# A change to a kernel

A Trainium2 kernel in raw Bass. Each change is traced through the code before it is run; then its result is given, and at the end why.

## The inputs

From the reference program:

~~~python
D_MODEL = 1024
BATCH = 1
SEQ = 512
DEPTH = 2
GRID_W = 64
CTX_LEN = 256
HEAD_DIM = 64
MIX_HALF = D_MODEL // 2
N_MOD = 9
D_FF = ((8 * D_MODEL // 3 + 127) // 128) * 128
EPS = 1e-6
ROPE_THETA = 10000.0
NEG = -1e30
N_EVEN = (DEPTH + 1) // 2
N_ODD = DEPTH // 2
A_HEADS = MIX_HALF // HEAD_DIM
A_KV_HEADS = A_HEADS // 4
WINDOW = 128
A_BLOCK = 128
A_W = A_HEADS * HEAD_DIM
A_KV = A_KV_HEADS * HEAD_DIM
B_GROUPS = MIX_HALF // HEAD_DIM
B_CHUNK = 128
B_W = B_GROUPS * HEAD_DIM
EVEN_SPLIT = [A_W, A_W + A_KV, A_W + 2 * A_KV, A_W + 2 * A_KV + B_W]
EVEN_IN = A_W + 2 * A_KV + 2 * B_W
EVEN_MIX = A_W + B_W
POOL_WINDOWS = (2, 4, 8, 16)
C_GROUPS = len(POOL_WINDOWS)
C_W = MIX_HALF
C_GROUP_W = C_W // C_GROUPS
D_HEADS = MIX_HALF // HEAD_DIM
D_W = D_HEADS * HEAD_DIM
NA_ROWS = 8
NA_COLS = 16
ODD_SPLIT = [C_W, C_W + D_W, C_W + 2 * D_W]
ODD_IN = C_W + 3 * D_W
ODD_MIX = C_W + D_W
DEPTH_2 = 1
HEAD_DIM_2 = 128
DN_HEADS = D_MODEL // 256
CONV_WIDTH = 4
CHUNK = 64
def setup_inputs(seed=0):
    out = dict(first_inputs(seed))
    for name, value in second_inputs(seed + 1).items():
        if name != "x":
            out[name + "_2"] = value
    return out
def setup_inputs(seed=0):
    import zlib
    import numpy as np
    out = dict(_drawn_inputs(seed))
    spreads = {}
    factors = {'ctx': 2.836,
     'a_q_gain': 8.0,
     'a_k_gain': 8.0,
     'a_sink': 8.0,
     'b_v_gain': 7.67,
     'b_bias': 3.44,
     'c_scale': 2.851,
     'd_q_gain': 8.0,
     'd_k_gain': 8.0,
     'd_rpb': 8.0,
     'norm_w_2': 5.685,
     'dn_dt_bias_2': 8.0,
     'dn_norm_w_2': 8.0,
     'q_norm_w_2': 8.0,
     'k_norm_w_2': 8.0}
    for name, (base, spread) in spreads.items():
        noise = np.random.default_rng([zlib.crc32(name.encode()), seed]).standard_normal(out[name].shape)
        drawn = base * np.exp(spread * noise) if base else spread * noise
        out[name] = jnp.asarray(drawn.astype(out[name].dtype))
    for name, factor in factors.items():
        out[name] = (out[name] * factor).astype(out[name].dtype)
    return out
~~~

## The kernel

This version passes the check below. Parts that the changes do not touch are left out, as marked.

~~~python
import concourse.bass as bass
from concourse import mybir
import math
import numpy as np
from contextlib import ExitStack
P = 128
D = 1024
KD = D // P
TX, TC = 512, 256
T = TX + TC
TZ = T + 2
ZROW = T + 64
# ... lines 13 to 24 left out
UNIT = WMAX // 2
UNITS = 7
HF = TX - P
# ... lines 28 to 44 left out
        self.name, self.tiles, self.chunks, self.mode = name, tiles, chunks, mode
# ... lines 46 to 62 left out
        self.first = k == 0 and stage.name.endswith("up0")
        self.made = (3, 4, 2) if k == 1 and stage.name.endswith("up0") else (0, 1, 2)
        self.order = (0, 1, 2, 3, 4, 6, 5) if self.first else tuple(range(UNITS))
def plan():
    stages = []
    for f in range(4):
        for i, (_, pairs) in enumerate(PARTS[f]):
# ... lines 70 to 79 left out
    second = [Stage("dn_in", 12, KD, "x"), Stage("dn_z", 4, KD, "x"), Stage("gates_dn", 8, KD, "x")]
# ... lines 81 to 86 left out
def stream(stages):
    ada = Stage("ada", ADA_START, 2, "own_x")
    tiles, mods = [], {}
# ... lines 90 to 101 left out
    for _ in range(ADA_START):
# ... lines 103 to 113 left out
def build(nc, t):
    f32, f32r = mybir.dt.float32, mybir.dt.float32r
    ALU, ACT, AX = mybir.AluOpType, mybir.ActivationFunctionType, mybir.AxisListType
    STAGES = plan()
    ST = {s.name: s for s in STAGES}
    TILES, ADA, MODS = stream(STAGES)
    PROD, NTILES = TILES[ADA_START:], len(TILES)
    ctx = ExitStack()
    with ctx:
        place = {"at": (nc.sbuf_base + 63) // 64 * 64}
# ... lines 124 to 127 left out
        def sb(name, at, shape, dt=f32):
            return nc.alloc_sbuf_tensor_at(name, [P] + list(shape), dt, offset=at)
# ... lines 130 to 136 left out
        FM_AT = region(words(5, UNIT))
        R_SIZE = 24 * words(T)
        R_AT = region(R_SIZE)
        SCR_AT = region(words(4, T))
# ... lines 141 to 153 left out
        ident = small("ident", [P])
# ... lines 155 to 162 left out
        ZQ_AT = region(words(4, P))
# ... lines 164 to 169 left out
        nmx = small("nmx", [4])
# ... lines 171 to 176 left out
        psum = ctx.enter_context(nc.psum_tensor("psum", [P, 4096], f32))
# ... lines 178 to 196 left out
        assert behind_last + words(D + ROW) <= hid_at and behind + words(D + ROW) <= R_AT + words(23, T)
        assert ZL_AT == ZH_AT + words(KD, ZROW)
        fgate = sb("fgate", SCR_AT, [2, FW])
        fup = sb("fup", SCR_AT + words(2, ROW), [2, FW])
        assert 4 * ROW <= 3 * T
        s_u = sb("s_u", SCR_AT + words(3, T), [FW])
        xin = sb("xin", ZH_AT, [6, D])
        adaw = sb("adaw", R_AT, [12, 1024])
        xsq = sb("xsq", SCR_AT, [2, D])
        rf = sb("rf", R_AT + words(23, T), [T])
        ev = sb("ev", R_AT, [15, T])
        e2 = R_AT + words(15, T)
# ... lines 209 to 214 left out
        assert e3 + words(6, 512) <= R_AT + words(23, T)
        epart = sb("epart", e3 + words(2, TX), [TX])
        esq = sb("esq", e3 + words(3, TX), [2, T])
# ... lines 218 to 227 stand in the diff
        er = sb("er", SCR_AT + words(4, 640) + words(3, P), [108])
        nsinks = sb("nsinks", SCR_AT + words(4, 640) + words(3, P) + words(112), [8])
        assert 4 * 640 + 3 * P + 120 <= 4 * T
        ox = sb("ox", R_AT, [8, TX])
        okv = sb("okv", R_AT + words(8, TX), [8, T])
        pcnt = sb("pcnt", R_AT + words(8, TX) + words(5, T), [4, TX])
        o2 = R_AT + words(8, TX) + words(8, T)
# ... lines 235 to 245 left out
        assert o3 + words(3, PADP) + words(4, P) + words(80) <= R_AT + words(23, T)
        assert 2 * 512 <= 3 * PADP
        od_s = sb("od_s", SCR_AT, [3, 512])
        osq = sb("osq", SCR_AT + words(2, T), [2, T])
        DW = TX + 4
        dn = sb("dn", R_AT, [12, DW])
# ... lines 252 to 298 left out
        def S(name):
            if name not in made:
                made[name] = ctx.enter_context(nc.semaphore(name))
            return made[name]
        raw_loaded = [S(f"raw_loaded{c}") if c % 2 == 0 else S(f"ada_loaded{c}") for c in range(2 * NRAW)]
        w_hi, w_lo, tile_done, drained = S("w_hi"), S("w_lo"), S("tile_done"), S("drained")
# ... lines 305 to 314 left out
        DUOS = []
        READS, COPIES = [0], [0]
        for tile in PROD:
            if isinstance(tile, Pair):
# ... lines 319 to 322 left out
                tile.waits = [[] for _ in range(UNITS)]
                if tile.first:
                    tile.banks, tile.sums_free = {0: 4, 1: 3, 2: 2, 3: 5, 4: 6, 6: 7, 5: 4}, banks.pop(0)
                    assert banks.pop(1) == tile.sums_free
                    tile.waits[5].append((snapped, copied + 1))
                    free = {2: (f_read, read + 1), 3: (f_read, read + 2), 5: (f_read, read + 3), 6: (f_read, read + 5),
                            7: (f_read, read + 6), 4: (f_gate, 3 * s + 2)}
                else:
                    a, b, c = (2, 3, 1) if odd else (4, 5, 0)
                    tile.banks = {0: a, 1: b, 2: a, 3: b, 4: a, 6: a, 5: c}
                    for step, sem, count in ((2, snapped, copied + 1), (3, snapped, copied + 2), (4, snapped, copied + 3),
                                             (6, f_read, read + 2)):
                        tile.waits[step].append((sem, count))
                    free = {a: (f_read, read + 4), b: (f_read, read + 1), c: (f_read, read + 3)}
                for step, bank in sorted(tile.banks.items()):
                    if bank in banks:
                        tile.waits[step].append(banks.pop(bank))
# ... lines 340 to 358 left out
            if tile.n in DR:
                last_in[slot] = (drained, DR[tile.n])
# ... lines 361 to 374 left out
        class Load:
# ... lines 376 to 383 left out
            def lo(self, a=0, b=None):
# ... lines 385 to 414 left out
        SPLITS, OWN, SUMS_AT = {}, {}, {}
# ... lines 416 to 430 left out
        for at in [(PROD[0].n, 0), (PROD[1].n, 0)]:
# ... lines 432 to 453 left out
        for n, beside in MODS.items():
# ... lines 455 to 461 left out
        def all_drained(stage):
            return DR[stage.n[-1]]
# ... lines 464 to 556 left out
        def chunk_products(stage, n, q, xh, xl):
            at = TILES[n].slot * stage.pitch
            hi, lo = hi_of(n), lo_of(n)
# ... lines 560 to 596 left out
        def act_tiles(act, stage, use=None):
# ... lines 598 to 742 left out
        EVEN, ODD, GROUPS = (5, UNITS + 1), (0, 3), ((5, 7), (2, 5), (0, 2))
# ... lines 744 to 749 left out
        def z_forms(act, k, c):
            raw_form, scale = forms(c // 2)[0], norm_scale(k)
            first, second = (EVEN, ODD)[c % 2]
# ... lines 753 to 756 left out
        def z_shifts(pool, k, c):
            layer, kind = NORM_SHIFT[k]
            raw_form = forms(c // 2)[0]
            first, second = (EVEN, ODD)[c % 2]
# ... lines 761 to 840 left out
        def norm_logs(act, k):
            act.wait_ge(n_sum, k + 1)
            at = norm_first(k)
            nc.scalar.activation(rf[:, at:T], psum[:, NPS[k] + at:NPS[k] + T], ACT.Ln,
                                 bias=eps_c[:, 0:1], scale=1.0 / D).then_inc(n_sd, 1)
# ... lines 846 to 855 left out
        def beside(pe, k, q):
# ... lines 857 to 876 left out
        def norm_act(act, k, tokens, scale, bias):
            act.wait_ge(n_sum, k + 1)
            nc.scalar.activation(ncol[:, 0:tokens // P], psum[:, NSUM:NSUM + tokens // P], ACT.Sqrt,
                                 bias=eps_c[:, 0:1], scale=1.0 / D).then_inc(n_sd, 1)
            act.wait_ge(mod_done, MOD_OF_NORM[k])
            for c in range(KD):
                act.wait_ge(n_t, c + 1)
                nc.scalar.activation(scr[:, c % 2, 0:tokens], scr[:, c % 2, 0:tokens], ACT.Identity,
                                     bias=bias(c, 0), scale=scale(c, 0)).then_inc(n_zf, 1)
# ... lines 886 to 963 left out
        def formed_act(act, f, up, pairs):
            for k, n in enumerate(up.n):
# ... lines 966 to 999 left out
                nc.scalar.activation(fgate[:, 1, 0:HF], fgate[:, 1, 0:HF], ACT.Silu,
                                     bias=fgate[:, 1, HF:HF + 1]).then_inc(f_silu, 1)
# ... lines 1002 to 1006 left out
                nc.scalar.activation(fgate[:, 0, TC:HF], fgate[:, 0, TC:HF], ACT.Silu,
                                     bias=fgate[:, 0, HF:HF + 1]).then_inc(silu_done, 1)
# ... lines 1009 to 1017 left out
        def formed_dve(dve, f, up, pairs):
            late = []
            for k, n in enumerate(up.n):
# ... lines 1021 to 1056 left out
                else:
                    own = [4, 5, 6] if OWN[n] or before.first else [2, 3, 4, 5, 6]
# ... lines 1059 to 1171 left out
        def ffn_act(act, f):
# ... lines 1173 to 1175 left out
            for up, down, pairs in ffn_parts(f):
                def silu(n, j):
# ... lines 1178 to 1186 left out
                    else:
                        act.wait_ge(gate_scaled, pairs + j // 2 + 1)
                        for g, _, _, a in up.parts:
                            part = to[:, a:a + (TX, TC)[g]]
                            last = nc.scalar.activation(part, part, ACT.Silu,
                                                        bias=gshift[:, j // 2 % 2, g:g + 1])
# ... lines 1193 to 1254 left out
        def link(eng, name, ins):
            chain[name] = chain.get(name, 0) + 1
            ins.then_inc(S(name + "_chain"), 1)
            eng.wait_ge(S(name + "_chain"), chain[name])
# ... lines 1259 to 1490 left out
        def head_roots(act, gr):
            act.wait_ge(hn_mm, gr.items[-1].k + 1)
            nc.scalar.activation(gr.rr[:, 0, 0:gr.total], psum[:, gr.sums:gr.sums + gr.total], ACT.Sqrt,
                                 bias=eps_c[:, 0:1], scale=gr.mean).then_inc(hn_sd, 1)
# ... lines 1495 to 1524 left out
        at_qk, at_s, at_e, at_p, at_t, at_pc, at_pv, at_o = [S("att_" + x) for x in
            ("scores", "scores_read", "exp", "probs", "transposed", "probs_t", "pv", "out")]
        O0, PT0 = 3072, 2048
        class Unit:
            def __init__(self, keys, segs, vals, out, s, pt):
                self.keys, self.segs, self.vals, self.out, self.s, self.pt = keys, segs, vals, out, s, pt
            def scores(self, c, w):
                return psum[:, 1024 + c:1024 + c + w]
            def probs(self, c, w):
                return self.s[:, self.i % 2, c:c + w]
# ... lines 1535 to 1545 left out
        def att_pe(pe, name, fill):
            us = units[name]
            for i in range(len(us) + 2):
                if i < len(us):
                    u = us[i]
                    if i >= 1:
                        pe.wait_ge(at_s, u.u)
                    for q, k, c, w in u.keys:
                        last = nc.tensor.matmul(u.scores(c, w), q, k, start=True, stop=True)
                    last.then_inc(at_qk, 1)
                if 1 <= i < len(us) + 1:
                    u = us[i - 1]
                    pe.wait_ge(at_p, u.u + 1)
                    if u.i >= 1:
                        pe.wait_ge(at_pc, u.u)
# ... lines 1561 to 1563 left out
                    last.then_inc(at_t, 1)
                if i > 1:
                    u = us[i - 2]
                    pe.wait_ge(at_pc, u.u + 1)
                    if u.i >= 1:
                        pe.wait_ge(at_o, u.u)
# ... lines 1570 to 1572 left out
                    last.then_inc(at_pv, 1)
                fill(att_fills(name)[i])
        def att_act(act, name, fill):
            us = units[name]
            for i in range(len(us) + 2):
                if 1 <= i < len(us) + 1:
                    u = us[i - 1]
                    act.wait_ge(at_t, u.u + 1)
                    if u.i >= 2:
                        act.wait_ge(at_pv, u.u - 1)
                    nc.scalar.activation(u.pt[:, u.u % 2, 0:len(u.vals) * P],
                                         psum[:, PT0:PT0 + len(u.vals) * P], ACT.Copy).then_inc(at_pc, 1)
                if i < len(us):
                    u = us[i]
                    w, k = len(u.vals) * P, u.u % 4
                    act.wait_ge(at_s, u.u + 1)
                    nc.scalar.activation(u.probs(0, w), u.probs(0, w), ACT.Exp, bias=nmx[:, k:k + 1],
                                         accum_out=rsum[:, k:k + 1]).then_inc(at_e, 1)
                fill(att_fills(name)[i])
        def att_dve(dve, name, fill, settle):
            us = units[name]
            def scale_scores(u):
                w, k = len(u.vals) * P, u.u % 4
                dve.wait_ge(at_qk, u.u + 1)
                if u.i > 1:
                    dve.wait_ge(at_t, u.u - 1)
# ... lines 1599 to 1602 left out
                link(dve, "dve", nc.vector.reduce_max(nmx[:, k:k + 1], u.probs(0, w), AX.X))
                nc.vector.tensor_scalar(nmx[:, k:k + 1], nmx[:, k:k + 1], -1.0, None, ALU.mult).then_inc(at_s, 1)
            def divide(u):
                w, k = len(u.vals) * P, u.u % 4
                dve.wait_ge(at_e, u.u + 1)
                link(dve, "dve", nc.vector.reciprocal(rinv[:, k:k + 1], rsum[:, k:k + 1]))
                nc.vector.tensor_scalar(u.probs(0, w), u.probs(0, w), rinv[:, k:k + 1], None,
                                        ALU.mult).then_inc(at_p, 1)
            for i in range(len(us) + 2):
# ... lines 1612 to 1615 left out
                if i < len(us):
                    divide(us[i])
                if i > 1:
                    u = us[i - 2]
                    dve.wait_ge(at_pv, u.u + 1)
                    nc.vector.tensor_copy(u.out, u.output()).then_inc(at_o, 1)
        ev_loaded, ev_mask_in = consts, S("masks_loaded")
        EV_IN = 16 * len(const_loads) + 48
        EQ, EU, EO = ST["ev_qkv"], ST["ev_uv"], ST["ev_out"]
        e_sq, e_sum, e_root, e_r, e_spr, e_kn, e_rot, e_part, e_rope = [S("ev_" + x) for x in
            ("sq", "sum", "root", "r", "spread", "k_normed", "rotated", "rot_parts", "roped")]
# ... lines 1627 to 1638 stand in the diff
            def __init__(self, *stages):
                self.units = [(s, k, q) for s in stages for k in range(s.tiles) for q in range(s.chunks)]
                self.at, self.late = 0, []
# ... lines 1642 to 1652 left out
        def even_pool(pool):
            pool.wait_ge(tile_done, done(EQ.n[0] - 1))
            pool.dma_start(ropea[:], t["c_ropea"]).then_inc(ev_loaded, 16)
            pool.dma_start(wst[:], t["wst"]).then_inc(ev_loaded, 16)
# ... lines 1657 to 1702 stand in the diff
        DRAIN, CUBE, TANH, GELU = at(-3, 0), at(-2, 1), at(-2, 2), at(-1, 3)
        VV_SQUARE, VV_GAIN, VV_SUM = [{i: k for i, k in x.items() if k < 4} for x in (at(-1, 3), at(0, 4), at(1, 5))]
        VV_ROOT = 15
        VV_STEPS = {16 + a: a for a in range(6)}
        MIX_STEPS = {34 + s: s for s in range(12)}
        CAT_ROWS = [QROW, QROW + 1, QROW + 2, UROW, UROW + 1, UROW + 2, UROW + 3, QROW + 3]
# ... lines 1709 to 1715 stand in the diff
                last = token_sums(c, sq[:, a * P:(a + 1) * P], pick)
            last.then_inc(sem, 1)
        def qk_sums(pe, i):
            pe.wait_ge(e_sq, i + 1)
            if i:
                pe.wait_ge(e_root, i)
            if i < 2:
                item_sums(pe, KROW + i, 6 * i, sel64[:, 18:19], e_sum, esq[:, i % 2])
# ... lines 1724 to 1730 left out
        def qk_square(act, i):
            row = KROW + i if i < 2 else QROW + i - 2
            act.wait_ge(drained, DR[EQ.n[row]])
            if i >= 2:
                act.wait_ge(e_sum, i - 1)
            nc.scalar.activation(esq[:, i % 2], ev[:, row, :], ACT.Square).then_inc(e_sq, 1)
        def qk_root(act, i):
            act.wait_ge(e_sum, i + 1)
            if i < 2:
                nc.scalar.activation(er[:, 6 * i:6 * i + 6], psum[:, E_SUM + 6 * i:E_SUM + 6 * i + 6], ACT.Sqrt,
                                     bias=eps_c[:, 0:1], scale=1.0 / 64).then_inc(e_root, 1)
            else:
                c = 12 * i - 12
                nc.scalar.activation(er[:, c:c + 12], psum[:, E_SUM + c:E_SUM + c + 12], ACT.Sqrt,
                                     bias=eps_c[:, 2:3], scale=1.0).then_inc(e_root, 1)
# ... lines 1746 to 1753 left out
        def k_spread(pe, i):
            pe.wait_ge(e_r, i + 1)
            if i:
                pe.wait_ge(e_kn, i)
# ... lines 1758 to 1762 left out
        def k_norm(dve, i):
            dve.wait_ge(e_spr, i + 1)
            nc.vector.scalar_tensor_tensor(ev[:, KROW + i, :], ev[:, KROW + i, :], cols[:, AK:AK + 1],
                                           psum[:, E_SPR:E_SPR + T], ALU.mult, ALU.mult).then_inc(e_kn, 1)
        ROTATIONS = [QROW, KROW, KROW + 1, QROW + 1, QROW + 2, QROW + 3]
        def rotate(pe, j):
            row = ROTATIONS[j]
            if row < 2:
                pe.wait_ge(e_kn, row + 1)
            else:
                pe.wait_ge(drained, DR[EQ.n[row]])
# ... lines 1774 to 1779 left out
        def rope(dve, j):
# ... lines 1781 to 1784 left out
            if j:
                dve.wait_ge(e_rope, j)
            nc.vector.tensor_tensor(epart[:], psum[:, E_ROT:E_ROT + TX], sin, ALU.mult).then_inc(e_part, 1)
# ... lines 1788 to 1794 left out
            nc.vector.tensor_tensor(x, x, epart[:], ALU.add).then_inc(e_rope, 1)
        def chunks_pe(pe, run, count):
            for s, k, q in run.take(count, True):
                n = s.n[k]
                if q == 0:
                    weights_ready(pe, n)
                last = chunk_products(s, n, q, zh, zl)
                if q == s.chunks - 1:
                    last.then_inc(tile_done, 1)
        def beside_act(act, run, i, count):
            row = lambda k: ev[:, VVROW + k, :]
            if i in DRAIN:
                k = DRAIN[i]
                act.wait_ge(drained, DR[EU.n[k]])
                if k:
                    act.wait_ge(g_done, k)
                else:
                    act.wait_ge(v_tr, 1)
                nc.scalar.activation(gpart[:], row(k), ACT.Square).then_inc(g_sq, 1)
            if i in TANH:
                k = TANH[i]
                act.wait_ge(g_cube, k + 1)
                nc.scalar.activation(gpart[:], gpart[:], ACT.Tanh, scale=GELU_CUBE * GELU_IN).then_inc(g_tanh, 1)
            for s, k, q in run.take(count, True):
                if q == 0:
                    hi_beside(act, s.n[k])
            if i in VV_SQUARE:
                k = VV_SQUARE[i]
                act.wait_ge(g_done, k + 1)
                if k >= 2:
                    act.wait_ge(v_sum, k - 1)
                nc.scalar.activation(esq[:, k % 2], row(k), ACT.Square, scale=0.5).then_inc(v_sq, 1)
            if i in VV_GAIN:
                k = VV_GAIN[i]
                nc.scalar.activation(row(k), row(k), ACT.Copy, scale=cols[:, BV + k:BV + k + 1]).then_inc(v_gained, 1)
            if i == VV_ROOT:
                act.wait_ge(v_sum, 4)
                nc.scalar.activation(vr[:], psum[:, E_SUM + 64:E_SUM + 112], ACT.Sqrt,
                                     bias=eps_c[:, 0:1], scale=1.0 / 64).then_inc(e_root, 1)
        def beside_dve(dve, run, i, count):
            row = lambda k: ev[:, VVROW + k, :]
            if i in DRAIN:
                k = DRAIN[i]
                drain_row(dve, EU, EU.n[k], ev[:, VVROW + k])
            if i in GELU:
                k = GELU[i]
                dve.wait_ge(g_tanh, k + 1)
                nc.vector.scalar_tensor_tensor(row(k), gpart[:], 1.0, row(k), ALU.add, ALU.mult).then_inc(g_done, 1)
            if i in CUBE:
                k = CUBE[i]
                dve.wait_ge(g_sq, k + 1)
                nc.vector.scalar_tensor_tensor(gpart[:], gpart[:], 1.0 / GELU_CUBE, row(k),
                                               ALU.add, ALU.mult).then_inc(g_cube, 1)
            for s, k, q in run.take(count, True):
                if q == 0:
                    lo_beside(dve, s.n[k])
            if i == VV_ROOT + 1:
                dve.wait_ge(e_root, 7)
                link(dve, "dve", nc.vector.reciprocal(vr[:], vr[:]))
                nc.vector.tensor_scalar(vr[:], vr[:], 0.5, None, ALU.mult).then_inc(e_r, 1)
# ... lines 1855 to 1863 left out
        def vv_rows_dve(dve, a):
            dve.wait_ge(e_r, 7)
            dve.wait_ge(vv_tr, a + 1)
            by_head = lambda ap: ap.rearrange("p (m h d) -> p m h d", m=4, h=2)
            r = vr[:].rearrange("p (m a h) -> p a m h", m=4, a=6)[:, a]
            nc.vector.tensor_tensor(by_head(vvt[:, a, :]), by_head(psum[:, E_MIX:E_MIX + 512]),
                                    r.unsqueeze(3).to_broadcast([P, 4, 2, 64]), ALU.mult).then_inc(vv_cp, 1)
# ... lines 1871 to 1883 left out
        def mix_dve(dve, s):
            a, first = s % 6, s // 6 * 2
            mix = psum[:, E_MIX:E_MIX + 256].rearrange("p (m n) -> p m n", m=2)
            dve.wait_ge(mx_mm, s + 1)
            link(dve, "dve", nc.vector.tensor_tensor(mb[:], mix, bbias[:, first:first + 2], ALU.add))
            u = ev[:, UROW + first:UROW + first + 2, a * P:(a + 1) * P]
            nc.vector.scalar_tensor_tensor(u, mb[:], 0.5, u, ALU.mult, ALU.mult).then_inc(mx_d, 1)
        CAT_PARTS = ((0, TX, TC), (TX, T, 0))
        def cat_hi(act, j):
            c, row = CAT_CHUNKS[j], CAT_ROWS[j]
            if row >= UROW:
                act.wait_ge(mx_d, 6 if c < 2 else 12)
            else:
                act.wait_ge(at_o, 12 * (c - 4) + 12)
            for s, e, to in CAT_PARTS:
                last = nc.scalar.activation(zh[:, c, to:to + e - s], ev[:, row, s:e], ACT.Copy)
            last.then_inc(ev_cat_hi, 1)
        def cat_lo(dve, j):
            c, row = CAT_CHUNKS[j], CAT_ROWS[j]
            dve.wait_ge(ev_cat_hi, j + 1)
            for s, e, to in CAT_PARTS:
                last = nc.vector.tensor_tensor(zl[:, c, to:to + e - s], ev[:, row, s:e],
                                               zh[:, c, to:to + e - s], ALU.subtract)
            last.then_inc(ev_cat_lo, 1)
        def even_pe(pe):
# ... lines 1909 to 1919 left out
            run = Along(EU)
            for turn in range(EV_TURNS):
                if turn == 0:
# ... lines 1923 to 1925 left out
                if turn == 1:
                    pe.wait_ge(e_kn, 2)
                    for a in range(6):
                        last = nc.tensor.transpose(psum[:, E_VT + a * P:E_VT + (a + 1) * P],
                                                   ev[:, VROW, a * P:(a + 1) * P], ident[:])
# ... lines 1931 to 1933 left out
                if turn == 2:
                    rotate(pe, 3)
                    qk_sums(pe, 5)
                if turn == 3:
                    rotate(pe, 4)
                if turn == 4:
# ... lines 1940 to 2005 stand in the diff
        def even_act(act):
            def along(n, k):
                if k == 0:
# ... lines 2009 to 2014 left out
            act_tiles(act, EQ, along)
            run = Along(EU)
            for turn in range(EV_TURNS):
# ... lines 2018 to 2058 stand in the diff
            def along(n, k):
                if k == 2:
                    dve.wait_ge(n_r, 2)
                    nc.vector.tensor_scalar(permqe[:], perm_a[:], cols[:, AQ:AQ + 1], None, ALU.mult).then_inc(e_perm, 1)
# ... lines 2063 to 2070 left out
            drain_to(dve, EQ, ev, norm=1, then=along)
            run = Along(EU)
            for turn in range(EV_TURNS):
                if turn == 0:
                    k_norm(dve, 1)
                rope(dve, turn + 1)
                if turn == 1:
                    dve.wait_ge(v_tr, 1)
                    for d in range(2):
                        last = nc.vector.tensor_copy(vdup[:, :, :, d, :], psum[:, E_VT:E_VT + T]
                                                     .rearrange("p (a g d) -> p a g d", a=6, g=2))
                    last.then_inc(v_cp, 1)
# ... lines 2083 to 2092 stand in the diff
                r = slice(u.k, u.k + 1)
                dve.wait_ge(at_sink, i + 1)
                link(dve, "dve", nc.vector.tensor_tensor(rsum[:, r], rsum[:, r], esink[:, r], ALU.add))
                link(dve, "dve", nc.vector.reciprocal(rinv[:, r], rsum[:, r]))
                nc.vector.tensor_scalar(u.probs(), u.probs(), rinv[:, r], None, ALU.mult).then_inc(at_p, 1)
            def maximum(i):
                u = EUNITS[i]
                m = nmx[:, u.k:u.k + 1]
# ... lines 2101 to 2124 stand in the diff
        OX, OKV0, OKV, OO = ST["od_in_x"], ST["od_in_kv0"], ST["od_in_kv"], ST["od_out"]
        od_loaded, OD_IN = consts, EV_IN + 32
        nb_in = [S("nb_or_swa_loaded0"), S("nb_or_swa_loaded1")]
        q_padded = S("odd_query_padded")
        pool_in, pool_mm, pool_cp = S("pooled"), S("pool_sum"), S("pool_copied")
        o_sq, o_sum, o_factors, o_rep, o_spr, o_kn, o_vals, o_cat_hi, o_cat_lo = [S("odd_" + x) for x in
            ("sq", "sum", "factors", "repeated", "spread", "k_normed", "values_turned", "cat_hi", "cat_lo")]
# ... lines 2132 to 2142 left out
        class OddUnit:
            def __init__(self, i):
                self.i, self.u, self.hd, self.n = i, total["u"] + i, i // 4, i % 4
                self.pair = i >= len(OD_CHUNKS) + 2
                self.second = i > len(OD_CHUNKS) + 2
# ... lines 2148 to 2150 left out
                if self.n < 3:
                    at, self.bias = self.n * P, nbias[:, self.hd % 2, 0:512]
                    self.keys = [(k[:, at:at + 256], 0, 256), (k[:, TX:T], 256, 256)]
                    tiles = (self.n, self.n + 1, 4, 5)
                else:
                    self.bias = nbias[:, self.hd % 2, 256:768]
                    self.keys = [(k[:, TX:T], 0, 256), (k[:, 0:P], 256, P), (k[:, 3 * P:TX], 256 + P, P)]
                    tiles = (4, 5, 0, 3)
# ... lines 2159 to 2167 left out
            def scores(self):
                at = O_S[self.pair and self.i % 2]
                return psum[:, at:at + 512]
            def probs(self):
                return od_s[:, self.i % 3, :]
# ... lines 2173 to 2203 left out
        def odd_pool(pool):
# ... lines 2205 to 2216 left out
            for hd in range(2, 8):
                pool.wait_ge(at_s, OU0 + 4 * (hd - 1))
# ... lines 2219 to 2231 left out
        def q_square(act, m):
            act.wait_ge(drained, DR[OX.n[4 + m]])
# ... lines 2234 to 2242 left out
        def k_square(act, m):
            act.wait_ge(drained, kv_done(m, 0))
# ... lines 2245 to 2260 left out
        def od_root(act, k):
# ... lines 2262 to 2265 left out
            nc.scalar.activation(f, psum[:, O_AUX:O_AUX + f.shape[-1]], ACT.Sqrt,
                                 bias=eps_c[:, 0:1], scale=1.0 / 64).then_inc(o_factors, 1)
# ... lines 2268 to 2270 left out
        def k_repeat(act, m):
            act.wait_ge(o_factors, factors(m + 1))
            nc.scalar.activation(osq[:, m % 2, :].rearrange("p (n d) -> p n d", n=12),
                                 od_factors(m + 1).unsqueeze(2).to_broadcast([P, 12, 64]),
                                 ACT.Copy).then_inc(o_rep, 1)
# ... lines 2276 to 2333 left out
        def odd_pe(pe):
# ... lines 2335 to 2365 left out
            def score(i):
                u = OUNITS[i]
                if i % 4 == 0:
                    pe.wait_ge(q_padded, 2 * u.m + 2)
                    pe.wait_ge(o_kn, 2 * u.m + 2)
                if i == len(OD_CHUNKS) + 3:
                    pe.wait_ge(drained, all_drained(OKV))
                if i:
                    pe.wait_ge(at_s, u.u - u.second)
                for k, c, w in u.keys:
                    last = nc.tensor.matmul(u.scores()[:, c:c + w], u.query, k, start=True, stop=True)
                last.then_inc(at_qk, 1)
            def transposes(i):
                u = OUNITS[i]
                pe.wait_ge(at_p, u.u + 1)
                if i:
                    pe.wait_ge(at_pc, u.u)
                for j in range(4):
                    last = nc.tensor.transpose(psum[:, O_PT + j * P:O_PT + (j + 1) * P],
                                               u.probs()[:, j * P:(j + 1) * P], ident[:])
                last.then_inc(at_t, 1)
            def values(i):
                pair = OUNITS[i:i + 2]
                pe.wait_ge(at_pc, pair[1].u + 1)
                if i % 8 == 0:
                    pe.wait_ge(o_vals, copied(pair[0].m, 1))
                if i:
                    pe.wait_ge(at_o, pair[0].u - 2 * pair[0].second)
                for j in range(4):
                    for u in pair:
                        last = nc.tensor.matmul(u.sums(), u.vals[j], od_pt[:, u.i % 2, j * P:(j + 1) * P],
                                                start=j == 0, stop=j == 3)
                last.then_inc(at_pv, 2)
# ... lines 2399 to 2482 left out
        def odd_dve(dve):
# ... lines 2484 to 2551 left out
            def divide(u):
                r = slice(u.k, u.k + 1)
                dve.wait_ge(at_e, u.u + 1)
                link(dve, "dve", nc.vector.reciprocal(rinv[:, r], rsum[:, r]))
                nc.vector.tensor_scalar(u.probs(), u.probs(), rinv[:, r], None, ALU.mult).then_inc(at_p, 1)
# ... lines 2557 to 2590 left out
        def along_pe(pe, run, count, then=None):
# ... lines 2592 to 2644 left out
        def bank(b, n=512):
# ... lines 2646 to 3126 left out
        for hd in range(4):
# ... lines 3128 to 3468 left out
        for first in heads:
# ... lines 3470 to 3478 left out
    row, col = (tok // 64).astype(f), (tok % 64).astype(f)
# ... lines 3480 to 3496 left out
    j, at = i // 32, i % 32 * 16 + i // 32 * 4
# ... lines 3498 to 3503 left out
        lo, hi = np.clip(tok - w // 2, 0, TX), np.clip(tok + w - w // 2, 0, TX)
        cnt[g] = f(1) / (hi - lo).astype(f)
    c["c_pcnt"] = np.broadcast_to(cnt[None], (P, 4, TX)).copy()
    same = q // 64 == k // 64
# ... lines 3508 to 3524 left out
    first = [0, 2, 1, 3]
# ... lines 3526 to 3537 left out
        for j, (at, pairs) in enumerate(PARTS[i]):
# ... lines 3539 to 3593 left out
~~~

## The check

Each version is built for the chip and then run in the instruction-level simulator with its race detector on. The run must end, and the outputs must be finite and agree with the reference within bounds. A version can fail by a data race, a semaphore race, a deadlock, NaN or inf, wrong values, a read of memory that it has not written, or a refusal by the build. The simulator fills memory that was never written with NaN and refuses most reads of bytes that still belong to an earlier tile.

## Change 1, to the kernel above

~~~diff
--- before.py
+++ after.py
@@ -218,10 +218,7 @@
         assert 3 * TX + 2 * T <= 6 * 512
         gpart = sb("gpart", R_AT + words(2, T), [T])
         mb = sb("mb", R_AT + words(2, T), [2, P])
-        zq = sb("zq", ZQ_AT, [4, P], f32r)
-        kh = sb("kh", FM_AT, [2, T], f32r)
-        kl = sb("kl", R_AT, [2, T], f32r)
-        ev_s = sb("ev_s", SCR_AT, [2, 640])
+        ev_s = [sb("ev_s", SCR_AT, [2, 640]), sb("ev_s_odd", FM_AT, [2, 640])]
         ev_pt = sb("ev_pt", SCR_AT + words(2, 640), [2, 640])
         ev_mask = sb("ev_mask", SCR_AT + words(4, 640), [2 * P])
         permqe = sb("permqe", SCR_AT + words(4, 640) + words(2, P), [P])
@@ -1627,12 +1624,11 @@
         e_perm, v_tr, v_cp, v_sq, v_sum, v_gained = [S(x) for x in
             ("ev_perm", "v_transposed", "v_copied", "vv_sq", "vv_sum", "vv_gained")]
         g_sq, g_cube, g_tanh, g_done = [S(x) for x in ("gelu_sq", "gelu_cube", "gelu_tanh", "gelu_done")]
-        at_sink, zq_lo = S("att_sink"), S("ev_query_lo")
-        ek_hi, eq_hi, ek_lo = e_sq, e_sq, e_kn
-        EK_HI, EQ_HI, EK_LO = 6, 9, 2
+        at_sink = S("att_sink")
         vv_tr, vv_cp, mx_mm, mx_d, ev_cat_hi, ev_cat_lo = [S(x) for x in
             ("vv_transposed", "vv_copied", "mix_sum", "mix_done", "ev_cat_hi", "ev_cat_lo")]
-        E_SUM, E_SPR, E_ROT, E_VT, E_S, E_PT, E_OUT, E_MIX = 3584, 2048, 3072, 2048, 1024, 2048, 3072, 3584
+        E_SUM, E_SPR, E_ROT, E_VT, E_PT, E_OUT, E_MIX = 3584, 2048, 3072, 2048, 2560, 3200, 3584
+        E_CTX = 1536
         KROW, VROW, QROW, VVROW, UROW = 0, 2, 3, 7, 11
         GELU_CUBE, GELU_IN = 0.044715, math.sqrt(2 / math.pi)
         class Along:
@@ -1657,46 +1653,44 @@
             pool.dma_start(bbias[:], t["bbias"]).then_inc(ev_loaded, 16)
             pool.wait_ge(n_sum, 2)
             pool.dma_start(ev_mask[:], t["c_ev_mask"]).then_inc(ev_mask_in, 16)
-            for i, u in enumerate(EUNITS):
-                if i < 4:
-                    pool.wait_ge(eq_hi, EQ_HI)
-                else:
-                    pool.wait_ge(at_pc, i - 3)
-                nc.gpsimd.tensor_tensor(u.place[u.beside], u.query, u.place[u.r], ALU.subtract).then_inc(zq_lo, 1)
         class EvenUnit:
             def __init__(self, u, hd, n):
                 self.u, self.hd, self.n = u, hd, n
                 r = self.r = slice(hd % 2 * 64, hd % 2 * 64 + 64)
-                self.beside = slice(64 - r.start, 128 - r.start)
                 g, s = hd // 4, slice(n * P, (n + 1) * P)
-                self.place = zq[:, hd % 2 * 2 + n % 2, :]
                 lo, hi = (max(n - 1, 0), min(n + 1, 3)) if n < 4 else (0, -1)
                 self.local = (hi - lo + 1) * P
-                self.keys = [((kh[:, g, TX:T], kl[:, g, TX:T]), 256, 256)]
-                if self.local:
-                    near = slice(lo * P, (hi + 1) * P)
-                    self.keys.append(((kh[:, g, near], kl[:, g, near]), 512, self.local))
-                self.own_s = 1024 if u < SECOND_S or u % 2 else 0
+                ctx, near = ev[r, KROW + g, TX:T], ev[r, KROW + g, lo * P:(hi + 1) * P]
+                if hd % 2 == 0:
+                    self.c0, at = E_CTX + 256, E_CTX + 512
+                    self.keys = [(ctx, self.c0, 256)] + [(near, at, self.local)] * (n < 4)
+                else:
+                    self.c0 = at = E_CTX - (self.local if n < 4 else 384)
+                    self.keys = [(near, at, self.local), (ctx, E_CTX, 256)] if n < 4 else [(ctx, at, 256)]
                 self.masks, self.mask_pe = None, []
-                if u >= SECOND_S:
-                    self.mask_pe = [(512, 0)] * (0 < n < 4) + [(512 + (n > 0) * P + P, P)] * (n < 3)
+                if u >= MASK_PE:
+                    self.mask_pe = [(at, 0)] * (0 < n < 4) + [(at + (n > 0) * P + P, P)] * (n < 3)
                 elif n in (1, 2):
-                    self.masks = (self.scores(512, 3 * P).rearrange("p (a k) -> p a k", a=3)[:, 0:3:2, :],
+                    self.masks = (psum[:, at:at + 3 * P].rearrange("p (a k) -> p a k", a=3)[:, 0:3:2, :],
                                   ev_mask[:].rearrange("p (a k) -> p a k", a=2))
                 elif n < 4:
-                    self.masks = (self.scores(512 + (n == 0) * P, P), ev_mask[:, (n == 0) * P:(n == 0) * P + P])
-                tiles = [4, 5] + list(range(lo, hi + 1))
+                    self.masks = (psum[:, at + (n == 0) * P:at + (n == 0) * P + P],
+                                  ev_mask[:, (n == 0) * P:(n == 0) * P + P])
+                own = list(range(lo, hi + 1))
+                tiles = [4, 5] + own if hd % 2 == 0 else own + [4, 5]
                 self.vals = [vdup[:, x, g, hd % 2, :] for x in tiles]
-                self.c0, self.w, self.k = 256, len(tiles) * P, u % 4
+                self.w, self.k = len(tiles) * P, u % 4
                 self.factor = 12 + 12 * (hd // 2) + 2 * n + hd % 2
                 self.query, self.pair_out = ev[r, QROW + hd // 2, s], ev[:, QROW + hd // 2, s]
-            def scores(self, c, w):
-                return psum[:, self.own_s + c:self.own_s + c + w]
+            def scores(self):
+                return psum[:, self.c0:self.c0 + self.w]
             def probs(self):
-                return ev_s[:, self.u % 2, 0:self.w]
-        SECOND_S = 32
+                return ev_s[self.u // 2 % 2][:, self.u % 2, 0:self.w]
+        MASK_PE = 32
         EUNITS = [EvenUnit(12 * m + 2 * n + j, 2 * m + j, n) for m in range(4) for n in range(6) for j in range(2)]
+        EPAIRS = [EUNITS[i:i + 2] for i in range(0, len(EUNITS), 2)]
         NE = total["u"] = len(EUNITS)
+        NEP = len(EPAIRS)
         EV_TURNS = 5
         def at(first, later):
             return {(5 * k - 5 + later if k else first): k for k in range(8)}
@@ -1709,7 +1703,7 @@
         CAT_CHUNKS = [4, 5, 6, 0, 1, 2, 3, 7]
         CAT_STEPS = {31: 0, 33: 1, 38: 2, 42: 3, 44: 4, 47: 5, 48: 6}
         def chunks_at(i):
-            return (1, 2, 1, 2, 2)[(i - 1) % 5] if i else 2
+            return 0 if i > 31 else (1, 2, 1, 2, 2)[(i - 1) % 5] if i else 2
         def item_sums(pe, row, at, pick, sem, sq):
             for a in range(6):
                 c = E_SUM + at + a * pick.shape[-1]
@@ -1940,66 +1934,65 @@
                     rotate(pe, 5)
                 chunks_pe(pe, run, 3)
             pe.wait_ge(v_cp, 1)
-            pe.wait_ge(ek_lo, EK_LO + 2)
+            pe.wait_ge(e_rope, 6)
             pe.wait_ge(drained, all_drained(EQ))
             pe.wait_ge(ev_mask_in, 16)
-            def score(i):
-                u = EUNITS[i]
-                pe.wait_ge(zq_lo, i + 1)
-                if i == SECOND_S:
-                    pe.wait_ge(drained, all_drained(EU))
-                elif i:
-                    pe.wait_ge(at_e, i if i < SECOND_S else i - 1)
-                for (k_hi, k_lo), c, w in u.keys:
-                    masks = u.mask_pe if c == 512 else []
-                    nc.tensor.matmul(u.scores(c, w), u.place, k_hi, start=True, stop=False)
-                    last = nc.tensor.matmul(u.scores(c, w), u.place, k_lo, start=False, stop=not masks)
-                    for at, m in masks:
-                        last = nc.tensor.matmul(u.scores(at, P), ident[:], ev_mask[:, m:m + P], start=False,
-                                                stop=(at, m) == masks[-1])
-                last.then_inc(at_qk, 1)
-            def transposes(i):
-                u = EUNITS[i]
-                pe.wait_ge(at_p, i + 1)
-                if i >= 1:
-                    pe.wait_ge(at_pc, i)
+            def score(p):
+                pair = EPAIRS[p]
+                if p:
+                    pe.wait_ge(at_e, 2 * p)
+                for j in range(len(pair[0].keys)):
+                    for u in pair:
+                        k, c, w = u.keys[j]
+                        own = [c <= at < c + w for at, _ in u.mask_pe]
+                        last = nc.tensor.matmul(psum[:, c:c + w], u.query, k, start=True, stop=not any(own))
+                for u in pair:
+                    for at, m in u.mask_pe:
+                        last = nc.tensor.matmul(psum[:, at:at + P], ident[:], ev_mask[:, m:m + P], start=False,
+                                                stop=(at, m) == u.mask_pe[-1])
+                last.then_inc(at_qk, 2)
+            def transposes(u):
+                pe.wait_ge(at_p, u.u + 1)
+                if u.u >= 1:
+                    pe.wait_ge(at_pc, u.u)
                 for j in range(len(u.vals)):
+                    if j == 4 and u.u >= 2:
+                        pe.wait_ge(at_o, u.u // 2 * 2 - 2)
                     last = nc.tensor.transpose(psum[:, E_PT + j * P:E_PT + (j + 1) * P],
                                                u.probs()[:, j * P:(j + 1) * P], ident[:])
                 last.then_inc(at_t, 1)
-            def values(i):
-                pair = EUNITS[i:i + 2]
-                pe.wait_ge(at_pc, i + 2)
-                if i >= 2:
-                    pe.wait_ge(at_o, i)
-                tiles = len(pair[0].vals)
+            def values(pair):
+                first, second = pair
+                pe.wait_ge(at_pc, second.u + 1)
+                if first.u:
+                    pe.wait_ge(at_o, first.u)
+                tiles = len(first.vals)
                 for j in range(tiles):
                     for u in pair:
                         last = nc.tensor.matmul(psum[u.r, E_OUT:E_OUT + P], u.vals[j],
                                                 ev_pt[:, u.u % 2, j * P:(j + 1) * P],
                                                 start=j == 0, stop=j == tiles - 1)
                 last.then_inc(at_pv, 2)
-            for i in range(SECOND_S + 1):
-                score(i)
-                chunks_pe(pe, run, chunks_at(i))
+            def beside_units(i):
                 if i in VV_SUM:
                     vv_sums(pe, VV_SUM[i])
-                if i >= 3 and i % 2:
-                    values(i - 3)
-                if i >= 1:
-                    transposes(i - 1)
                 if i in VV_STEPS:
                     vv_rows_pe(pe, VV_STEPS[i])
-            score(SECOND_S + 1)
-            for i in range(SECOND_S + 1, NE + 2):
-                if i + 1 < NE:
-                    score(i + 1)
-                if i % 2:
-                    values(i - 3)
-                if i <= NE:
-                    transposes(i - 1)
                 if i in MIX_STEPS:
                     mix_pe(pe, MIX_STEPS[i])
+            for p in range(NEP + 2):
+                if p < NEP:
+                    score(p)
+                chunks_pe(pe, run, chunks_at(2 * p))
+                if p >= 2:
+                    values(EPAIRS[p - 2])
+                if 1 <= p <= NEP:
+                    transposes(EPAIRS[p - 1][0])
+                beside_units(2 * p)
+                chunks_pe(pe, run, chunks_at(2 * p + 1))
+                if 1 <= p <= NEP:
+                    transposes(EPAIRS[p - 1][1])
+                beside_units(2 * p + 1)
             def chunk_there(q):
                 pe.wait_ge(ev_cat_lo, CAT_CHUNKS.index(q) + 1)
             products(pe, EO, zh, zl, ready=chunk_there)
@@ -2018,41 +2011,29 @@
                 if turn < 3:
                     qk_root(act, turn + 3)
                 beside_act(act, run, turn - EV_TURNS, 3)
-                if turn in (2, 3):
-                    act.wait_ge(e_rope, turn)
-                    nc.scalar.activation(kh[:, turn - 2, :], ev[:, KROW + turn - 2, :], ACT.Copy).then_inc(ek_hi, 1)
-            def query_hi(i):
-                u = EUNITS[i]
-                return nc.scalar.activation(u.place[u.r], u.query, ACT.Copy)
-            act.wait_ge(e_rope, 6)
-            for i in range(4):
-                last = query_hi(i)
-            last.then_inc(eq_hi, 1)
-            for i in range(NE + 2):
-                if i < NE:
-                    u = EUNITS[i]
-                    act.wait_ge(at_s, i + 1)
-                    nc.scalar.activation(u.probs(), u.scores(u.c0, u.w), ACT.Exp, bias=nmx[:, u.k:u.k + 1],
+            def copy_turned(u):
+                act.wait_ge(at_t, u.u + 1)
+                if u.u >= 2:
+                    act.wait_ge(at_pv, u.u // 2 * 2)
+                nc.scalar.activation(ev_pt[:, u.u % 2, 0:u.w], psum[:, E_PT:E_PT + u.w], ACT.Copy).then_inc(at_pc, 1)
+            for p in range(NEP + 2):
+                for u in EPAIRS[p] if p < NEP else ():
+                    act.wait_ge(at_s, u.u + 1)
+                    nc.scalar.activation(u.probs(), u.scores(), ACT.Exp, bias=nmx[:, u.k:u.k + 1],
                                          scale=er[:, u.factor:u.factor + 1],
                                          accum_out=rsum[:, u.k:u.k + 1]).then_inc(at_e, 1)
                     nc.scalar.activation(esink[:, u.k:u.k + 1], cols[:, SINK + u.hd:SINK + u.hd + 1], ACT.Exp,
                                          bias=nmx[:, u.k:u.k + 1]).then_inc(at_sink, 1)
-                if 1 <= i < NE - 3:
-                    act.wait_ge(at_qk, i)
-                    query_hi(i + 3)
-                if 1 <= i <= NE:
-                    u = EUNITS[i - 1]
-                    act.wait_ge(at_t, i)
-                    if i >= 3:
-                        act.wait_ge(at_pv, (i - 1) // 2 * 2)
-                    nc.scalar.activation(ev_pt[:, u.u % 2, 0:u.w], psum[:, E_PT:E_PT + u.w], ACT.Copy).then_inc(at_pc, 1)
-                if i >= 3 and i % 2:
-                    u = EUNITS[i - 3]
-                    act.wait_ge(at_pv, i - 1)
+                if p >= 2:
+                    u = EPAIRS[p - 2][0]
+                    act.wait_ge(at_pv, u.u + 2)
                     nc.scalar.activation(u.pair_out, psum[:, E_OUT:E_OUT + P], ACT.Copy).then_inc(at_o, 2)
-                beside_act(act, run, i, chunks_at(i))
-                if i in CAT_STEPS:
-                    cat_hi(act, CAT_STEPS[i])
+                for i in (2 * p, 2 * p + 1):
+                    if 1 <= p <= NEP:
+                        copy_turned(EPAIRS[p - 1][i % 2])
+                    beside_act(act, run, i, chunks_at(i))
+                    if i in CAT_STEPS:
+                        cat_hi(act, CAT_STEPS[i])
             cat_hi(act, 7)
             form_act(act, 2, EO)
         def even_dve(dve):
@@ -2083,10 +2064,6 @@
                 if 1 <= turn <= 3:
                     qk_factor(dve, turn + 2)
                 beside_dve(dve, run, turn - EV_TURNS, 3)
-                if turn >= 3:
-                    g = turn - 3
-                    dve.wait_ge(ek_hi, EK_HI + g + 1)
-                    nc.vector.tensor_tensor(kl[:, g, :], ev[:, KROW + g, :], kh[:, g, :], ALU.subtract).then_inc(ek_lo, 1)
             dve.wait_ge(e_r, 6)
             def divide(i):
                 u = EUNITS[i]
@@ -2101,24 +2078,24 @@
                 dve.wait_ge(at_qk, i + 1)
                 if u.masks:
                     link(dve, "dve", nc.vector.tensor_tensor(u.masks[0], u.masks[0], u.masks[1], ALU.add))
-                link(dve, "dve", nc.vector.reduce_max(m, u.scores(u.c0, u.w), AX.X))
+                link(dve, "dve", nc.vector.reduce_max(m, u.scores(), AX.X))
                 nc.vector.tensor_scalar(m, m, er[:, 48 + u.factor:49 + u.factor], nsinks[:, u.hd:u.hd + 1],
                                         ALU.mult, ALU.min).then_inc(at_s, 1)
             dve.wait_ge(ev_mask_in, 16)
-            for i in range(NE + 2):
-                if SECOND_S <= i < NE:
-                    maximum(i)
-                if 1 <= i <= NE:
-                    divide(i - 1)
-                if i < SECOND_S:
-                    maximum(i)
-                if i - 1 in VV_STEPS:
-                    vv_rows_dve(dve, VV_STEPS[i - 1])
-                if i - 1 in MIX_STEPS:
-                    mix_dve(dve, MIX_STEPS[i - 1])
-                beside_dve(dve, run, i, chunks_at(i - 1) if i else 0)
-                if i - 1 in CAT_STEPS:
-                    cat_lo(dve, CAT_STEPS[i - 1])
+            for p in range(NEP + 2):
+                if p < NEP:
+                    maximum(2 * p)
+                    maximum(2 * p + 1)
+                for i in (2 * p, 2 * p + 1):
+                    if i - 1 in VV_STEPS:
+                        vv_rows_dve(dve, VV_STEPS[i - 1])
+                    if i - 1 in MIX_STEPS:
+                        mix_dve(dve, MIX_STEPS[i - 1])
+                    if p < NEP:
+                        divide(i)
+                    beside_dve(dve, run, i, chunks_at(i - 1) if i else 0)
+                    if i - 1 in CAT_STEPS:
+                        cat_lo(dve, CAT_STEPS[i - 1])
             cat_lo(dve, 7)
             dve.wait_ge(mod_done, 12)
             form_dve(dve, 2, EO, lambda c, g: mod[:, 0, 5, c, g:g + 1])
~~~

### Trace

1. The hunks, in order.
 - Buffers: `zq`, `kh` and `kl` go. `ev_s` becomes two `[2, 640]` tensors, one at SCR_AT and one at FM_AT.
 - Semaphores and PSUM: `zq_lo` and the `ek_*`/`eq_hi` aliases go. E_PT moves to 2560, E_OUT to 3200, and E_CTX = 1536 is new.
 - Pool: the query-lo loop goes.
 - EvenUnit: float32 keys on 64 partitions, scores around 1536, tile order by head parity, and EPAIRS.
 - `chunks_at` gives 0 after 31.
 - PE: scores by pair, a new `at_o` wait at j == 4, and a new loop.
 - ACT: hi copies go, and the loop runs by pair.
 - DVE: `kl` goes, two maxima come first, then the divides.

2. Space. `ev_s_odd` needs 1280 words at FM_AT, where `kh` had 2*768 = 1536. It fits. Rows 0 and 1 of `ev` were overlaid by `kl`. They now stay as roped keys, and `gpart` and `mb` begin at row 2, so the keys survive.

3. Are the keys present on both partition halves? The old matmul contracted q_hi on `u.r` and q_lo on `beside` against one `kh[:, g]`. That requires the same key on both halves, so `ev[r, KROW + g]` is correct for either parity. Query and key start on the same partition. `pe.wait_ge(e_rope, 6)` covers all rotations, since all six rows increment `e_rope`.

4. PSUM columns.
 - Even head, n=1: ctx 1792..2047 (bank 3), near 2048..2431 (bank 4), c0 = 1792, w = 640.
 - Odd head, n=1: near 1152..1535 (bank 2), ctx 1536..1791 (bank 3), c0 = 1152, w = 640.
 - n=4: even 1792..2047, odd 1152..1407, each w = 256.
 
 No matmul crosses a bank. Values follow the same order: `[4, 5] + own` or `own + [4, 5]`. For n ≥ 4 `near` is an empty slice, built but never an operand. Whether building it is accepted is not printed.

5. Accumulation. Could a ctx `start=True` destroy an open group? Masks from u=32 accumulate only in near, which is bank 4 or bank 2. For n < 4 both ctx writes are in bank 3 and finish as single matmuls. `own` is true only for near. For n=0 the mask lands at `at + P`, for n=3 at `at`, both inside near. This closes.

6. Row tiles. The Trainium skill warns of two row tiles writing one bank and quadrant. The order is even ctx (bank 3), odd near (bank 2), even near (bank 4), odd ctx (bank 3). The two bank 3 writes come from different row tiles. Odd near separates them on the second row tile and is at least as long as even ctx (256 or 384 columns against 256). Matmuls start and end in program order, so even ctx has ended before odd ctx starts. This closes.

7. Slot reuse. `score(p)` waits `at_e, 2 * p`, so both exps of pair p-1 have read the scores. Exp of pair p+2 rewrites the probabilities of pair p. ACT has by then passed `act.wait_ge(at_t, u.u + 1)` for both units of p at its step p+1. `ev_pt` is guarded by `at_pv, u.u // 2 * 2`, the previous pair. `nmx`, `rsum` and `esink` have four columns, and DVE has divided pair p before the maxima of p+2. These close.

8. Deadlock. At p=2 PE runs score(2), chunks(4), values(pair 0), transposes(u2), chunks(5), transposes(u3). ACT runs exp 4 and 5, the output of pair 0, then copies 2 and 3. DVE runs maxima 4 and 5, then divides. transposes(u2) needs `at_p` 3 from DVE step 1. values(pair 0) needs `at_pc` 2 from ACT step 1. At p=25 only values(pair 23) and its output copy remain. No cycle appears.

9. Side work. EU has 8 tiles, taken as 8 chunks each, 64 in all. Turns give 14 (the third take is cut at the tile's end), i=0 gives 2, and i=1..30 give 6*8 = 48. The sum is 64, so stopping after 31 loses nothing. The last drain, i=30, needs the count after i=30, which is 64. CAT_STEPS 38 waits `at_o` 36, and the output of pair 17 comes earlier in ACT step 19. CAT 47 waits `mx_d` 12, and the DVE mix at i=46 precedes any wait on it. These close.

10. Bank 6. E_PT tile j=4 is 3072..3199, and E_OUT is 3200..3327, the same bank. ACT reads E_OUT with `nc.scalar.activation(u.pair_out, psum[:, E_OUT:E_OUT + P], ...)`. Is the j=4 transpose ordered with it? The guard is `pe.wait_ge(at_o, u.u // 2 * 2 - 2)`.
 - u=2 (n=1, five tiles): the guard waits for 0. PE has just issued values(pair 0). ACT reads E_OUT of pair 0 after `at_pv` 2. The other waits are `at_p` 3 and `at_pc` 2, both earlier than that read.
 - u=4 (n=2): the guard waits for 2, meaning pair 0. The live read is pair 1, which brings `at_o` to 4. values(pair 1) already waited for 2, so the guard adds nothing.
 - u=3: `at_pc` 3 follows the pair output on the in-order ACT queue, and that increment comes from a later completed activation. This unit is covered.
 
 So for the first unit of each five-tile pair, nothing orders a PE write of bank 6 with an ACT read of bank 6 over all quadrants. The old layout had the transposes in banks 4 and 5 and the output alone in bank 6.

11. Bank 3. DVE runs `maximum(2 * p)` then `maximum(2 * p + 1)`. The first raises `at_s` to 2p+1, and ACT starts exp(2p), which reads 1792..2047 in bank 3. DVE meanwhile runs reduce_max of the odd unit, whose range for n < 4 includes 1536..1791, also bank 3. At p=0, exp reads 1792..2303 (512 columns) while DVE masks and reduces 1280..1791. `score(0)` filled both units before one `at_qk` increment of 2, and no `at_e` wait stands between the two maxima. In the old code `score(i)` waited for `at_e`, or the units used different bank pairs. The Trainium skill's PSUM page counts reads against reads as a collision on one bank and quadrant. This is a second unordered bank sharing, met in the first pair, though columns are disjoint.

12. Bank 7 holds only E_SUM and E_MIX, as before. Banks 4 and 5: `v_cp` is waited before score(0), and E_PT begins at 2560, past bank 4. These close.

13. Weighing. Data values, counts and reuse hold. Two bank sharings are unordered: ACT and DVE reads of bank 3 from the first pair on, and the j=4 transpose against the E_OUT read in bank 6 from u=2, where the added guard is two counts too small. Bank 3 is met first and is unordered on every pair with n < 4. The forecast is a PSUM bank conflict. The doubt is whether the check flags disjoint columns of one bank.

Verdict before the run: it fails with a data race (chance of passing: 36 in 100).

### Result

The version failed with a data race.

~~~text
PsumBankConflict: PSUM bank conflict (core 0): PE WRITE(psum) and the earlier PE WRITE(psum) both use PSUM bank 3, partitions 0-31, and nothing orders them: the earlier instruction is PE instruction #3862 and engine PE is only synchronized with PE instructions through #3843. PSUM collision: two Tensor Engine matmuls from different row tiles (stationary operands at SBUF partitions 0 and 64, tiling mode 64x128) write the same PSUM bank quadrant (partitions 0-127 and 0-127) without ordering. The PE array runs different row tiles of one tiling mode concurrently; on trn2 this is NRT error 1004 (PSUM_COLLISION) at 4 or more fp32 columns per matmul and silently wrong sums at 1-2 columns.
Prior Instruction I-18296 :  PE Matmult wait:S[masks_loaded]>=16 out=[dt.float32@psum_set+1792:[[4096, 128], [1, 256]]] in=[dt.float32@ev_103_set+512:[[11520, 64], [1, 256]], dt.float32@ev_103_set+2304:[[11520, 64], [1, 128]]] start_tensor_calc=True stop_tensor_calc=True tile_size=(64, 128) tile_position=(0, 0) 
Current Instruction I-18299 :  PE Matmult out=[dt.float32@psum_set+1536:[[4096, 128], [1, 256]]] in=[dt.float32@ev_103_set+737792:[[11520, 64], [1, 256]], dt.float32@ev_103_set+739584:[[11520, 64], [1, 128]]] start_tensor_calc=True stop_tensor_calc=True tile_size=(64, 128) tile_position=(64, 0)  update:S[att_scores]+=2
~~~

## Trying a fix

In `score(0)` the even ctx matmul writes 1792..2047 from SBUF partition 0; the odd one writes 1536..1791 from partition 64. Both lie in bank 3, and no PE wait stands between them. I-18296 and I-18299 are these two writes. Step 6 closed this on the odd near matmul between them, but queue order does not order row tiles. `self.c0 = at = E_CTX - ...` with the even `E_CTX + 256` set it off. The repair needs completion of even ctx before odd ctx. Spare banks cannot supply it: EU products likely hold 0 and 1. For n >= 4 odd ctx is in bank 2. Steps 10 and 11 name two further unordered sharings, mended here: the j == 4 guard is two short, and exp can start before the second maximum.

~~~diff
--- before.py
+++ after.py
@@ -1947,4 +1947,6 @@
                         own = [c <= at < c + w for at, _ in u.mask_pe]
                         last = nc.tensor.matmul(psum[:, c:c + w], u.query, k, start=True, stop=not any(own))
+                        if j == 0 and u is pair[0] and len(u.keys) > 1:
+                            link(pe, "pe", last)
                 for u in pair:
                     for at, m in u.mask_pe:
@@ -1958,5 +1960,5 @@
                 for j in range(len(u.vals)):
                     if j == 4 and u.u >= 2:
-                        pe.wait_ge(at_o, u.u // 2 * 2 - 2)
+                        pe.wait_ge(at_o, u.u // 2 * 2)
                     last = nc.tensor.transpose(psum[:, E_PT + j * P:E_PT + (j + 1) * P],
                                                u.probs()[:, j * P:(j + 1) * P], ident[:])
@@ -2019,5 +2021,5 @@
             for p in range(NEP + 2):
                 for u in EPAIRS[p] if p < NEP else ():
-                    act.wait_ge(at_s, u.u + 1)
+                    act.wait_ge(at_s, u.u // 2 * 2 + 2)
                     nc.scalar.activation(u.probs(), u.scores(), ACT.Exp, bias=nmx[:, u.k:u.k + 1],
                                          scale=er[:, u.factor:u.factor + 1],
~~~

The chain wait makes even ctx complete before odd ctx. Both maxima now precede either exp, and the j == 4 transpose waits for the latest output copy. No cycle appears: ACT needs only maxima of its own step, and `values` is issued before the guarded transpose. One semaphore is added where `ev_query_lo` went. Left are left-out waits on bank 7, FM_AT users and the order of full-height mask matmuls after half-height ones. These weigh less than the closed faults. Chance of passing: 77 in 100.

The patched version passed the check.

One line named above is not the deciding one: for n < 4, `self.c0 = at = E_CTX - ...` places odd near, and `(ctx, E_CTX, 256)` puts odd ctx in bank 3. The pass confirms that a PE wait between the two row tiles ends the reported conflict; the bank 3 and bank 6 mends were not tested alone, and the patched version was not run on a chip. `link` waits at once, so odd near in bank 2 waits too, which the bank 3 conflict does not require. For n >= 4 the exp wait is also unneeded: the two units' scores then lie in banks 3 and 2.

## Why change 1 failed

The PSUM page's tiling quote gives the rule: different row tiles may not write one bank at the same time, and software must order them. The old scores used a full 128-partition query, so they had no row tiles to order.

A chip may be open to the collision: row tiles run concurrently, with starts about 4 ns apart, and the PSUM page measures error 1004 at four or more columns. Here even context streams 256 columns and odd near at least 256 on the other row tile, so whether these two writes truly overlap was not measured.

The trace in hindsight. Step 6 named the very pair and closed it wrongly: "even ctx has ended before odd ctx starts. This closes." Between writes from different row tiles of one tiling mode to one bank and quadrant, the check takes no order from PE queue order or from a matmul in between. So the verdict was right by another cause, steps 10 and 11. Step 13's "Bank 3 is met first" meant ACT against DVE; the PE pair inside `score(0)` comes before it. Steps 10 and 11 name real unordered sharings by the PSUM page, and the patched version orders both. The failing run stopped before either, so neither is confirmed by a message.

To carry over. When a change makes matmuls use different row tiles, for instance with operands at partitions 0 and 64, list the PSUM bank and the 32-partition quadrants of every output. Where two row tiles of one tiling mode write one bank and quadrant, require that a semaphore wait on the earlier write's completion or an explicit drain stands before the later one; issue order and matmuls in between do not count.
